# A change to a kernel

A Trainium2 kernel in raw Bass. Each change is traced through the code before it is run; then its result is given, and at the end why.

## The inputs

From the reference program:

~~~python
D_MODEL = 1024
BATCH = 1
SEQ = 256
DEPTH = 2
N_A = DEPTH // 2
N_B = DEPTH - N_A
H_A = 4
DK_A = D_MODEL // H_A
DV_A = 2 * DK_A
WIDTH_A = H_A * DV_A
CHUNK = 128
ROPE_BASE_A = 10000.0
H_B = 16
QK_NOPE = 128
QK_ROPE = 64
V_HEAD = 128
Q_LORA = 768
KV_LORA = 512
WIDTH_B = H_B * V_HEAD
Q_BLOCK = 128
ROPE_BASE_B = 10000.0
IN_A = H_A * DK_A * 2 + WIDTH_A + WIDTH_A
IN_B = Q_LORA + WIDTH_B
DEEPNORM_ALPHA = (2.0 * DEPTH) ** 0.25
DEEPNORM_BETA = (8.0 * DEPTH) ** -0.25
DEPTH_2 = 1
CHUNK_2 = 64
D_RNN = 1024
RNN_BLOCKS = 16
RNN_BLOCK_DIM = D_RNN // RNN_BLOCKS
CONV_WIDTH = 4
LRU_C = 8.0
N_HEADS = 16
N_KV_HEADS = 4
HEAD_DIM = 64
D_ATTN = N_HEADS * HEAD_DIM
D_KV = N_KV_HEADS * HEAD_DIM
IDX_HEADS = 8
IDX_DIM = 64
TOPK_MAX = 256
D_FF = 4 * D_MODEL
N_BRANCHES = 2
EPS = 1e-6
SPLITS = (D_RNN, D_RNN, D_ATTN, D_KV, D_KV, IDX_HEADS * IDX_DIM, IDX_DIM, IDX_HEADS, N_BRANCHES * D_MODEL)
_drawn_inputs = setup_inputs
def setup_inputs(seed=0):
    out = dict(first_inputs(seed))
    for name, value in second_inputs(seed + 1).items():
        if name != "x":
            out[name + "_2"] = value
    return out
def setup_inputs(seed=0):
    import zlib
    import numpy as np
    out = dict(_drawn_inputs(seed))
    spreads = {}
    factors = {'b_q_norm': 8.0,
     'kv_norm': 8.0,
     'norm1_w_2': 3.254,
     'rg_ba_2': 8.0,
     'rg_bx_2': 8.0,
     'q_norm_w_2': 8.0,
     'k_norm_w_2': 8.0,
     'idx_k_norm_w_2': 4.378,
     'gate_b_2': 8.0,
     'norm2_w_2': 3.208}
    for name, (base, spread) in spreads.items():
        noise = np.random.default_rng([zlib.crc32(name.encode()), seed]).standard_normal(out[name].shape)
        drawn = base * np.exp(spread * noise) if base else spread * noise
        out[name] = __import__('jax').numpy.asarray(drawn.astype(out[name].dtype))
    for name, factor in factors.items():
        out[name] = (out[name] * factor).astype(out[name].dtype)
    return out
~~~

## The kernel

This version passes the check below. Parts that the changes do not touch are left out, as marked.

~~~python
import numpy as np
import concourse.bass as bass
from concourse import mybir
F32 = mybir.dt.float32
F32R = mybir.dt.float32r
ACT = mybir.ActivationFunctionType
ALU = mybir.AluOpType
AX = mybir.AxisListType
P = 128
D = 1024
S = 256
NT = S // P
KD = D // P
HA, DKA, DVA = 4, 256, 512
WA = HA * DVA
# ... lines 16 to 19 left out
DOWN = KVL + 2 * ROPE
QC, KC = NOPE + ROPE, NOPE + VH
# ... lines 22 to 27 left out
IDX_SCALE = (float(ID) ** -0.5) * (float(IH) ** -0.5)
NH = HC + HKV + 1
COLUMNS = ("b_q_norm", "kv_norm", "norm1_w_2", "rg_ba_2", "rg_bx_2", "rg_lambda_2", "conv_b_2", "gate_b_2", "norm2_w_2")
COLUMNS_C = (("norm1_w_2", 8), ("norm2_w_2", 8), ("rg_ba_2", 8), ("rg_bx_2", 8), ("rg_lambda_2", 8), ("conv_b_2", 8),
# ... lines 32 to 38 stand in the diff
RL = 5
U_RET, U_AOUT, U_QLAT, U_DOWN, U_PAIR, U_BOUT = 0, 24, 32, 36, 40, 72
U_QKVI, U_RNNX, U_MAIN, U_OATTN, U_WOUT, U_FFIN, U_FFOUT, U_END = 80, 88, 92, 108, 112, 116, 132, 148
TURN = {"a": -2, "qlat": 2, "lat": 5, "h": 5, "hs": 9, "ya": 13, "res": 17}
ROOT = {"ret": 0, "ln0": 4, "qlat": 6, "lat": 7, "ln1": 8, "rms": 10, "heads": 11}
SEMAPHORES = (
    *(f"w_landed{r}" for r in range(RING)), "w_hi", "w_lo", "w_used",
    "x_in0", "x_in1", *(f"w_first{n}" for n in range(2 * FIRST)), "first_hi", "first_lo", "x_hi", "x_lo", "warm_in", "res_x", "ident_in", "ropeA_in", "decay_in", "lnw0_in", "lnw1_in", "tablesB_in", "columns_in", "kw_in",
    "rgw_in", "out0", "out1",
    "v_own", "a_own", "g_own",
    "turned", "turned_hi", "turned_lo", "norm_turned", "norm_hi", "norm_lo", "rs_var", "rs_std",
    "a_raw", "a_sin", "a_rope", "a_scored", "a_sm", "a_v0", "a_v1", "a_inner", "a_o", "a_gate", "a_gated0", "a_gated1",
    "a_oturned", "a_oT_hi", "a_oT_lo",
    "o_prod", "ln_t0", "ln_t1",
    "b_squared", "b_qlat", "b_lat", "b_xr", "b_rotated", "b_kr", "b_gate", "b_scored", "b_pmax", "b_masked", "b_pexp", "b_p",
    "b_pturned", "b_pT", "b_valued", "b_og", "b_oT_hi", "b_oT_lo", "b_qn", "b_cos", "b_sin", "b_qr", "b_kn", "b_v",
    "c_sq", "c_total", "c_h0", "c_h1", "c_drain_a", "c_drain_v", "c_kw_hi", "c_kw_lo", "c_sp_in", "c_sp_exp", "c_zeros",
# ... lines 56 to 62 stand in the diff
        self.engine, self.sem, self.n = engine, sem, 0
    def mark(self, instruction):
        instruction.then_inc(self.sem, 1)
        self.n += 1
    def wait(self):
        self.engine.wait_ge(self.sem, self.n)
# ... lines 69 to 77 left out
class Kernel:
    def __init__(self, nc, d, out):
        self.nc, self.d, self.out = nc, d, out
        self.T, self.V, self.A, self.G, self.SP = nc.tensor, nc.vector, nc.scalar, nc.gpsimd, nc.sync
# ... lines 82 to 85 left out
        self.ps = nc.alloc_psum_tensor("ps", [P, 8, 512], F32)
        self.top = (nc.sbuf_base + 31) // 32 * 32
        self.at = {}
# ... lines 89 to 92 left out
    def place(self, name, shape, dtype=F32, at=None):
        at = self.top if at is None else at
        size = int(np.prod(shape[1:])) * 4
        t = self.nc.alloc_sbuf_tensor_at(name, shape, dtype, offset=at)
        self.top = at + (size + 31) // 32 * 32
        if self.top > self.nc.sbuf_usable_end:
            raise ValueError(f"{name} ends {self.top - self.nc.sbuf_usable_end} bytes after the SBUF")
        self.at[name] = at
        return t
def place_shared(k):
    k.st = k.place("st", [P, NT, 2, 6])
    k.mv = k.place("mv", [P, NT, 2])
    norms = k.place("norms", [P, 4, NT])
    k.rs, k.shift = norms[:, 0, :], norms[:, 3, :]
    k.tmp = [norms[:, 1 + n, :] for n in range(2)]
    k.ident = k.place("ident", [P, P])
    k.top = (k.top + 63) // 64 * 64
    k.raw = [k.place(f"w_raw{r}", [P, SLOT]) for r in range(RING)]
    k.hi = k.place("w_hi_ring", [P, RING, SLOT], F32R)
# ... lines 112 to 117 stand in the diff
    k.a_oT = [k.place("a_oT_hi", [P, WA // P, S], F32R, at=k.phase), k.place("a_oT_lo", [P, WA // P, S], F32R)]
    k.a_raw = k.place("a_qk_raw", [P, 4, S])
    k.a_tcos = k.place("a_tcos", [P, 4, S])
    k.a_tsin = k.place("a_tsin", [P, 4, S])
# ... lines 122 to 133 left out
    k.a_xraw = k.place("a_x_raw", [P, KD, S])
    k.a_warm = k.place("a_warm", [P, 512], F32R, at=k.at["a_o"])
def place_latent(k):
    k.b_oT = [k.place("b_oT_hi", [P, HB, S], F32R, at=k.phase), k.place("b_oT_lo", [P, HB, S], F32R)]
# ... lines 138 to 174 left out
    k.c_columns, k.vec, at = columns, {}, 0
    for name, n in COLUMNS_C:
        k.vec[name], at = columns[:, at:at + n], at + n
# ... lines 178 to 203 left out
    k.c_fr = k.place("c_fr", [P, 4, 2, S])
# ... lines 205 to 209 left out
def sp_program(k):
# ... lines 211 to 226 left out
    k.SP.dma_start(k.res[:, :, :], d["x"][0].rearrange("(t p) n -> p t n", p=P)).then_inc(s["res_x"], 16)
# ... lines 228 to 255 left out
    for t in range(NT):
        k.SP.wait_ge(s["ff_done"], NT + t + 1)
        k.SP.dma_start(k.out[0, t * P:(t + 1) * P, 512:D], k.res[:, t, 512:D]).then_inc(s["out1"], 16)
# ... lines 259 to 266 left out
    k.T.matmul(out, lh, rh, start=start, stop=False, skip_group_check=True)
    k.T.matmul(out, lh, rl, start=False, stop=False, skip_group_check=True)
    return k.T.matmul(out, ll, rh, start=False, stop=stop, skip_group_check=True)
def weights(k, u, nk, cols):
    wait_lo(k, k.T, u)
    return parts(k, u, nk, cols)
def parts(k, u, nk, cols):
    return [z[:, u % RING, 0:nk * cols].rearrange("p (k n) -> p k n", k=nk) for z in (k.hi, k.lo)]
def token_major(k, u, xT, k0, nk, cols, outs, first, last, ready=None):
    wh, wl = weights(k, u, nk, cols)
    for n in range(nk):
        if ready is not None and n % 2 == 0:
            k.T.wait_ge(k.s[ready[0]], ready[1] + (k0 + n) // 2 + 1)
        for t in range(NT):
            x = tuple(z[:, k0 + n, t * P:(t + 1) * P] for z in xT)
            m = mm3(k, outs[t], x, (wh[:, n, :], wl[:, n, :]), first and n == 0, last and n == nk - 1)
    m.then_inc(k.s["w_used"], 1)
def feature_major(k, u, xT, nk, cols, outs, ready=None):
    wh, wl = parts(k, u, nk, cols) if u < FIRST else weights(k, u, nk, cols)
    for part in (range(0, nk // 2), range(nk // 2, nk)):
        for c, out in enumerate(outs):
            for n in part:
                if ready is not None and c == 0 and n % 2 == 0:
                    k.T.wait_ge(k.s[ready[0]], ready[1] + n // 2 + 1)
                if u < FIRST and c == 0 and n % 2 == 0:
                    k.T.wait_ge(k.s["first_lo"], PIECES * u + n // 2 + 1)
# ... lines 293 to 298 stand in the diff
    for _ in range(WARM):
        k.T.matmul(k.ps[:, 7, :], k.hi[:, u % RING, 0:P], k.hi[:, u % RING, 0:512], start=True, stop=True, skip_group_check=True)
def pe_turn_pair(k, name, pair, src, bank):
# ... lines 302 to 305 left out
def pe_turn_first(k, layer, t):
    k.T.wait_ge(k.s[f"ln_t{t}"], 2 * layer + 1)
    for tile in range(4):
        m = k.T.transpose(first_tiles(k, t)[:, tile, :], k.res[:, t, tile * P:(tile + 1) * P], k.ident[:, :])
    m.then_inc(k.s["norm_turned"], 1)
def first_tiles(k, t):
    return k.ps[:, 4:6, :].rearrange("p b (n t s) -> p (b n) t s", n=2, t=NT)[:, :, t, :]
def pe_turn_second(k, layer):
    for t in range(NT):
        k.T.wait_ge(k.s[f"ln_t{t}"], 2 * layer + 2)
    for pair in (2, 3):
# ... lines 317 to 325 stand in the diff
            for n in range(4):
                if (t, b, n) == (0, 1, 2):
                    pe_turn_first(k, layer, 1)
                x = tuple(z[:, n, t * P:(t + 1) * P] for z in k.xT)
                m = mm3(k, k.ps[:, 2 * b + t, 0:cols], x, tuple(z[:, n, :] for z in w[b]), n == 0, False)
            if t == 1:
                m.then_inc(s["w_used"], 1)
                if b == 0:
                    pe_turn_second(k, layer)
def pe_program(k):
    T, s, ps = k.T, k.s, k.ps
    T.wait_ge(s["warm_in"], 1)
    for _ in range(16):
        T.matmul(ps[:, 7, :], k.a_warm[:, 0:P], k.a_warm[:, :], start=True, stop=True, skip_group_check=True)
# ... lines 340 to 350 left out
    T, s, ps = k.T, k.s, k.ps
# ... lines 352 to 385 left out
    T, s = k.T, k.s
# ... lines 387 to 402 left out
def pe_retention_hooks(k):
    T, s = k.T, k.s
    def first():
        T.wait_ge(s["a_oT_lo"], 2 * (HA - 1))
        T.wait_ge(s["a_raw"], 2 * HA)
        T.wait_ge(s["a_sm"], HA)
# ... lines 409 to 416 left out
    return {0: [first], 3: [gates_read], 5: [last_head], 6: [last_split]}
def pe_output(k, layer, u, oT, hooks):
# ... lines 419 to 423 left out
    for hook in hooks.get(6, ()):
        hook()
    w = [weights(k, u + 6 + b, 4, 512) for b in range(2)]
# ... lines 427 to 432 stand in the diff
def pe_latents(k):
    T, s, ps = k.T, k.s, k.ps
    for b in range(2):
        token_major(k, U_QLAT + 2 + b, k.xT, 4, 4, 384, [ps[:, 2 * b + t, 0:384] for t in range(NT)], False, True,
                    ("turned_lo", TURN["a"]))
    T.wait_ge(s["turned_lo"], TURN["a"] + 4)
    for j in range(4):
        wh, wl = weights(k, U_DOWN + j, 2, DOWN)
        for n in range(2):
            first, last = j == 0 and n == 0, j == 3 and n == 1
            for t in range(NT):
                x = tuple(z[:, 2 * j + n, t * P:(t + 1) * P] for z in k.xT)
                mm3(k, ps[:, 4 + t, :], x, (wh[:, n, 0:KVL], wl[:, n, 0:KVL]), first, last)
            x = tuple(z[:, 2 * j + n, :] for z in k.xT)
            m = mm3(k, ps[:, 6, 0:S], (wh[:, n, KVL:DOWN], wl[:, n, KVL:DOWN]), x, first, last)
        m.then_inc(s["w_used"], 1)
# ... lines 449 to 452 left out
    T, s, ps, par = k.T, k.s, k.ps, pair % 2
# ... lines 454 to 468 left out
    T, s, i = k.T, k.s, 2 * pair + h
# ... lines 470 to 475 left out
def pe_values(k, pair, h):
    T, s, par, i = k.T, k.s, pair % 2, 2 * pair + h
# ... lines 478 to 482 left out
    T.matmul(out[:, P:2 * P], k.b_v[:, par, 1, cols], k.b_pT[:, h, 2 * P:3 * P], start=False, stop=True,
             skip_group_check=True).then_inc(s["b_valued"], 1)
def pe_pair(k, pair):
    T, s, ps = k.T, k.s, k.ps
# ... lines 487 to 490 left out
    if pair == 0:
# ... lines 492 to 496 left out
        T.wait_ge(s["turned_lo"], TURN["qlat"] + 3)
# ... lines 498 to 500 left out
    for n in range(2):
        wh, wl = weights(k, u + 1 + n, 3, 2 * QC)
# ... lines 503 to 508 left out
        m.then_inc(s["w_used"], 1)
# ... lines 510 to 513 left out
    else:
        T.wait_ge(s["turned_lo"], TURN["lat"] + 2)
    wh, wl = weights(k, u + 3, 4, 2 * KC)
# ... lines 517 to 526 left out
    m.then_inc(s["w_used"], 1)
# ... lines 528 to 534 left out
    T, s, last = k.T, k.s, HB // 2 - 1
# ... lines 536 to 558 left out
    bank = pe_small_bank(k, i)
# ... lines 560 to 566 left out
    bank = pe_small_bank(k, i)
# ... lines 568 to 571 left out
def pe_recurrence_gates(k, i, n):
    bank = pe_small_bank(k, i)
    k.T.matmul(bank[:, 0:S], k.c_rgw[:, 0, n, :], k.c_xc[:, n, :], start=True, stop=True, skip_group_check=True)
    k.T.matmul(bank[:, S:2 * S], k.c_rgw[:, 1, n, :], k.c_xc[:, n, :], start=False, stop=True,
               skip_group_check=True).then_inc(k.s["small_mm"], 1)
def pe_attention_scores(k, g):
    T, s, ps = k.T, k.s, k.ps
# ... lines 579 to 582 left out
    for r in range(4):
        tile = 4 * (g // 2) + r
        T.matmul(ps[:, 4, r * P:(r + 1) * P], k.c_qT[:, tile, 0:P], k.c_kz[:, g, 0:P], start=r == 0, stop=True,
                 skip_group_check=True)
# ... lines 587 to 590 left out
    T, s, ps = k.T, k.s, k.ps
# ... lines 592 to 595 left out
    for b, bank in enumerate(TURN_BANKS):
# ... lines 597 to 601 left out
    T, s, ps = k.T, k.s, k.ps
# ... lines 603 to 613 left out
    T, s = k.T, k.s
# ... lines 615 to 620 left out
def pe_hybrid(k):
    T, s, ps = k.T, k.s, k.ps
# ... lines 623 to 658 left out
    for n in range(16):
# ... lines 660 to 682 left out
        feature_major(k, U_MAIN + n, k.c_yT if n >= 12 else k.xT, KD, S, halves(ps[:, n % 2, :]))
# ... lines 684 to 693 left out
    for n in range(4):
        feature_major(k, U_OATTN + n, k.c_yT, KD, S, halves(ps[:, n, :]), ("turned_lo", TURN["ya"]) if n == 0 else None)
    for half in range(2):
        T.wait_ge(s["mix_lo"], 2 * half + 2)
# ... lines 698 to 703 stand in the diff
        T.wait_ge(s["res_in"], n // 2 + 1)
# ... lines 705 to 712 stand in the diff
            T.wait_ge(s["ff_lo"], 2 * q + 2)
            token_major(k, U_FFOUT + 8 * b + q, k.c_fT, 4 * q, 4, 512, outs, q == 0, q == 7)
    w = [weights(k, U_FFOUT + 14 + q, 4, 512) for q in range(2)]
    for t in range(NT):
        for n in range(8):
            x = tuple(z[:, 24 + n, t * P:(t + 1) * P] for z in k.c_fT)
            m = mm3(k, outs[t], x, tuple(z[:, n % 4, :] for z in w[n // 4]), False, n == 7)
        m.then_inc(s["ff_half"], 1)
def act_hi(k, u):
# ... lines 722 to 724 left out
    if u >= RING:
        k.A.wait_ge(k.s["w_used"], u - RING + 1)
    k.A.activation(k.hi[:, u % RING, :], k.raw[u % RING][:, :], ACT.Copy).then_inc(k.s["w_hi"], 1)
def act_piece(k, u, n):
    if n % 2 == 0:
        k.A.wait_ge(k.s[f"w_first{2 * u + n // 2}"], 16)
    k.A.activation(k.hi[:, u, piece(n)], k.raw[u][:, piece(n)], ACT.Copy).then_inc(k.s["first_hi"], 1)
def act_turned(k, name, pair, bank, hi, weight=None):
    k.A.wait_ge(k.s["turned"], TURN[name] + pair + 1)
    if weight is None:
        k.A.activation(hi[:, 2 * pair:2 * pair + 2, :], bank.rearrange("p (k s) -> p k s", k=2), ACT.Copy).then_inc(
            k.s["turned_hi"], 1)
        return
    for n in range(2):
# ... lines 739 to 747 stand in the diff
    A, s, d, ps = k.A, k.s, k.d, k.ps
    for n in range(4):
        tiles = slice(2 * n, 2 * n + 2)
        A.wait_ge(s[f"x_in{n // 2}"], 16)
        A.activation(k.xT[0][:, tiles, :], k.a_xraw[:, tiles, :], ACT.Copy).then_inc(s["x_hi"], 1)
# ... lines 753 to 759 left out
    for n, name in enumerate(("ln_g", "ln_b")):
# ... lines 761 to 772 left out
    for n in (2, 3):
        act_turned(k, "a", n, ps[:, 4 + n, :], k.xT[0])
    act_latents(k)
# ... lines 776 to 782 stand in the diff
def act_retention(k, h):
    A, s, ps = k.A, k.s, k.ps
    u = U_RET + 6 * h
# ... lines 786 to 788 left out
    A.wait_ge(s["w_used"], u + 2)
    if h:
        A.wait_ge(s["a_rope"], h)
    for n in range(2):
        A.activation(k.a_raw[:, 2 * n:2 * n + 2, :], ps[:, n, :].rearrange("p (k s) -> p k s", k=2), ACT.Copy).then_inc(s["a_raw"], 1)
# ... lines 794 to 799 left out
    A.wait_ge(s["w_used"], u + 4)
    A.activation(k.a_v[:, 0, :], ps[:, 4, :], ACT.Copy).then_inc(s["a_v0"], 1)
    act_hi(k, u + 4 + AHEAD)
    act_hi(k, u + 5 + AHEAD)
    act_root(k, ROOT["ret"] + h, k.a_tmp)
    A.wait_ge(s["w_used"], u + 6)
# ... lines 806 to 808 left out
def act_turned_head(k, h, banks):
    for n in range(2):
        k.A.wait_ge(k.s["a_oturned"], 2 * h + n + 1)
        k.A.activation(k.a_oT[0][:, 4 * h + 2 * n:4 * h + 2 * n + 2, :], k.ps[:, banks[n], :].rearrange("p (k s) -> p k s", k=2),
                       ACT.Copy).then_inc(k.s["a_oT_hi"], 1)
# ... lines 814 to 828 stand in the diff
        act_hi(k, U_QLAT + n + AHEAD)
        if n >= 2:
            b = n - 2
            A.wait_ge(s["w_used"], U_QLAT + n + 1)
# ... lines 833 to 835 left out
    act_root(k, ROOT["qlat"], k.tmp)
    for n in range(4):
        act_hi(k, U_DOWN + n + AHEAD)
    for n in range(3):
        if n == 0:
            A.wait_ge(s["tablesB_in"], 16 * 5)
        act_turned(k, "qlat", n, ps[:, 1 + n, :], k.b_qlatT[0], k.b_qnorm)
    A.wait_ge(s["w_used"], U_DOWN + 4)
# ... lines 844 to 846 left out
    act_root(k, ROOT["lat"], k.tmp)
def act_exps(k, pair, h):
    A, s, i = k.A, k.s, 2 * pair + h
    A.wait_ge(s["b_pmax"], i + 1)
    for q, cols in enumerate((slice(0, P), slice(P, 3 * P))):
        m = A.activation(k.b_p[:, h, cols], k.b_p[:, h, cols], ACT.Exp, bias=k.b_nmax[:, h, q:q + 1], accum_out=k.b_rsum[:, h, q:q + 1])
    m.then_inc(s["b_pexp"], 1)
def act_pT(k, pair, h):
    A, s, i = k.A, k.s, 2 * pair + h
# ... lines 856 to 858 left out
    A.activation(k.b_pT[:, h, :], k.ps[:, 6, 0:3 * P], ACT.Copy).then_inc(s["b_pT"], 1)
def act_oT(k, pair):
    k.A.wait_ge(k.s["b_og"], pair + 1)
    k.A.activation(k.b_oT[0][:, 2 * pair:2 * pair + 2, :], k.b_og[:, :, :], ACT.Copy).then_inc(k.s["b_oT_hi"], 1)
def act_pair(k, pair):
    A, s, ps, par = k.A, k.s, k.ps, pair % 2
    u = U_PAIR + 4 * pair
    act_hi(k, u + AHEAD)
    A.wait_ge(s["w_used"], u + 1)
# ... lines 868 to 877 left out
    A.wait_ge(s["w_used"], u + 3)
    A.activation(k.b_qn[:, par, :, :], ps[:, 1, :].rearrange("p (h s) -> p h s", h=2), ACT.Copy).then_inc(s["b_qn"], 1)
# ... lines 880 to 886 left out
    A.wait_ge(s["w_used"], u + 4)
    A.activation(k.b_kn[:, par, :, :], ps[:, 3, :].rearrange("p (h s) -> p h s", h=2), ACT.Copy).then_inc(s["b_kn"], 1)
def act_attention_output(k):
    A, s, d, last = k.A, k.s, k.d, HB // 2 - 1
# ... lines 891 to 909 left out
    A, s = k.A, k.s
# ... lines 911 to 917 left out
def act_hybrid(k):
    A, s, ps, vec = k.A, k.s, k.ps, k.vec
# ... lines 920 to 924 left out
    for n in range(1, 8):
        act_hi(k, U_QKVI + n + AHEAD)
        if n == 1:
            A.wait_ge(s["c_total"], 1)
            for b in range(2):
                cols = slice(b * 512, (b + 1) * 512)
                A.activation(k.c_h[:, 1, cols], k.res[:, 1, cols], ACT.Copy, scale=k.rs[:, 1:2]).then_inc(s["c_h1"], 1)
# ... lines 932 to 944 left out
        A.wait_ge(s["w_used"], U_QKVI + n + 1)
        bank, root = ps[:, 2 * (b % 2), :], k.rs[:, 0:1]
# ... lines 947 to 954 left out
        if b == 1:
# ... lines 956 to 961 left out
            A.activation(k.c_kw[0][:, :, :], k.c_kw_raw[:, :, :], ACT.Copy).then_inc(s["c_kw_hi"], 1)
# ... lines 963 to 969 left out
    for n in range(4):
# ... lines 971 to 982 left out
        A.wait_ge(s["w_used"], U_RNNX + n + 1)
        for c in range(2):
            tile = 2 * n + c
            m = A.activation(k.c_xc[:, tile, :], ps[:, n, c * S:(c + 1) * S], ACT.Identity, bias=vec["conv_b_2"][:, tile:tile + 1],
                             scale=vec["conv_w_2"][:, 24 + tile:25 + tile])
        m.then_inc(s["c_conv0"], 1)
    for n in range(16):
# ... lines 990 to 1005 left out
        elif n == 5:
            k.a_own.wait()
            A.activation(k.c_rr[:, :, :], k.c_rr[:, :, :], ACT.Sqrt).then_inc(s["rec_root"], 1)
        elif n == 9:
            A.wait_ge(s["rec_y"], 1)
            A.activation(k.c_yT[0][:, :, :], k.c_gel[:, :, :], ACT.Copy).then_inc(s["rec_yhi"], 1)
        if n >= 8 and n % 2 == 0:
            act_attention_pT(k, (n - 8) // 2)
        bank = ps[:, n % 2, :]
        if n < 12:
            A.wait_ge(s["w_used"], U_MAIN + n + 1)
        if n < 4:
            A.activation(k.c_gel[:, 2 * n:2 * n + 2, :], bank.rearrange("p (k s) -> p k s", k=2), ACT.Gelu_apprx_tanh).then_inc(s["gelu"], 1)
        elif n < 12:
            half, t0 = (n - 4) // 4, 2 * (n % 4)
            if n == 8:
                A.wait_ge(s["rec_scan"], KD)
# ... lines 1023 to 1028 left out
    A.wait_ge(s["w_used"], U_OATTN)
    for n in range(4):
        act_turned(k, "ya", n, ps[:, 4 + n, :], k.c_yT[0])
    for n in range(4):
        act_hi(k, U_OATTN + n + AHEAD)
        A.wait_ge(s["mix_sum"], n + 1)
        A.activation(k.xT[0][:, 2 * n:2 * n + 2, :], k.c_g0[:, 2 * n:2 * n + 2, :], ACT.Copy, scale=0.5).then_inc(s["mix_hi"], 1)
# ... lines 1036 to 1038 left out
    A, s, hn, bank = k.A, k.s, k.vec["head_norms"], k.ps[:, 4 + i % 4, :]
# ... lines 1040 to 1054 left out
def act_index_scores(k, i, hd):
    A, s = k.A, k.s
# ... lines 1057 to 1059 left out
    A.activation(k.c_rl[:, hd % RL, :], k.ps[:, 4 + i % 4, 0:3 * P], ACT.Relu).then_inc(s["small_read"], 1)
def act_recurrence_gates(k, i, n):
    A, s, bank = k.A, k.s, k.ps[:, 4 + i % 4, :]
    A.wait_ge(s["small_mm"], i + 1)
    A.activation(k.c_rr[:, n, :], bank[:, 0:S], ACT.Sigmoid, bias=k.vec["rg_ba_2"][:, n:n + 1])
    A.activation(k.c_ig[:, n, :], bank[:, S:2 * S], ACT.Sigmoid, bias=k.vec["rg_bx_2"][:, n:n + 1]).then_inc(s["small_read"], 1)
def head_scale(k, g):
    first = 8 * (g // 2) + g % 2
    return k.c_qs[:, :, first:first + 7:2]
def act_attention_exps(k, g):
    A, s = k.A, k.s
# ... lines 1071 to 1073 left out
    for r in range(4):
        for q, cols in enumerate(QCOLS):
            m = A.activation(k.c_p[:, r, cols], k.c_p[:, r, cols], ACT.Exp, bias=k.c_smx[:, q, r:r + 1],
                             scale=head_scale(k, g)[:, q, r:r + 1], accum_out=k.c_ssum[:, q, r:r + 1])
    m.then_inc(s["sc_exp"], 1)
def act_attention_pT(k, g):
    A, s = k.A, k.s
    pT = k.c_pT[:, :, :].rearrange("p r n -> p (r n)")
    for b, bank in enumerate(TURN_BANKS):
        A.wait_ge(s["pt_mm"], 3 * g + b + 1)
        if g and b == 0:
            A.wait_ge(s["val_mm"], g)
        A.activation(pT[:, b * 512:(b + 1) * 512], k.ps[:, bank, :], ACT.Copy).then_inc(s["pt_in"], 1)
# ... lines 1087 to 1093 stand in the diff
    for n in range(16):
        act_hi(k, U_FFIN + n + AHEAD)
# ... lines 1096 to 1102 stand in the diff
        act_hi(k, U_FFOUT + n + AHEAD)
def dve_lo(k, u):
    if u >= U_END:
        return
    k.V.wait_ge(k.s["w_hi"], u + 1 - FIRST)
    k.V.tensor_tensor(k.lo[:, u % RING, :], k.raw[u % RING][:, :], k.hi[:, u % RING, :].bitcast(F32), ALU.subtract).then_inc(
        k.s["w_lo"], 1)
def dve_piece(k, u, n):
    k.V.wait_ge(k.s["first_hi"], PIECES * u + n + 1)
    k.V.tensor_tensor(k.lo[:, u, piece(n)], k.raw[u][:, piece(n)], k.hi[:, u, piece(n)].bitcast(F32), ALU.subtract).then_inc(
        k.s["first_lo"], 1)
def dve_turned(k, name, pair, bank, xT, weight=None):
    k.V.wait_ge(k.s["turned_hi"], TURN[name] + pair + 1)
    hi, lo = xT
    if weight is None:
        tiles = slice(2 * pair, 2 * pair + 2)
        k.V.tensor_tensor(lo[:, tiles, :], bank.rearrange("p (k s) -> p k s", k=2), hi[:, tiles, :].bitcast(F32),
                          ALU.subtract).then_inc(k.s["turned_lo"], 1)
        return
    for n in range(2):
        tile = 2 * pair + n
        m = k.V.scalar_tensor_tensor(lo[:, tile, :], bank[:, n * S:(n + 1) * S], weight[:, tile:tile + 1],
                                     hi[:, tile, :].bitcast(F32), ALU.mult, ALU.subtract)
    m.then_inc(k.s["turned_lo"], 1)
def dve_root(k, i, var, out, eps, tmp, scale=1.0, meanwhile=None):
    V, own = k.V, k.v_own
    V.tensor_scalar(tmp[0], var, scale, eps, ALU.mult, ALU.add).then_inc(k.s["rs_var"], 1)
    if meanwhile:
        meanwhile()
    V.wait_ge(k.s["rs_std"], i + 1)
    own.mark(V.reciprocal(out, tmp[1]))
    own.wait()
    own.mark(V.tensor_tensor(tmp[1], out, out, ALU.mult))
    own.wait()
    own.mark(V.tensor_tensor(tmp[1], tmp[1], tmp[0], ALU.mult))
    own.wait()
    own.mark(V.tensor_scalar(tmp[1], tmp[1], -0.5, 1.5, ALU.mult, ALU.add))
    own.wait()
    own.mark(V.tensor_tensor(out, out, tmp[1], ALU.mult))
    own.wait()
def dve_program(k):
    V, s, ps = k.V, k.s, k.ps
    V.memset(k.a_warm[:, :].bitcast(F32), 0.0).then_inc(s["warm_in"], 1)
    for n in range(4):
        tiles = slice(2 * n, 2 * n + 2)
        V.wait_ge(s["x_hi"], n + 1)
        V.tensor_tensor(k.xT[1][:, tiles, :], k.a_xraw[:, tiles, :], k.xT[0][:, tiles, :].bitcast(F32), ALU.subtract).then_inc(s["x_lo"], 1)
# ... lines 1150 to 1170 left out
    V.wait_ge(s["columns_in"], 16)
# ... lines 1172 to 1174 left out
def dve_retention(k, h):
    V, s, ps, own = k.V, k.s, k.ps, k.v_own
# ... lines 1177 to 1188 left out
    own.wait()
    V.tensor_tensor(qk[:, 0::2, :], tcos[:, 0::2, :], tsin[:, 1::2, :], ALU.subtract)
    V.tensor_tensor(qk[:, 1::2, :], tcos[:, 1::2, :], tsin[:, 0::2, :], ALU.add).then_inc(s["a_rope"], 1)
# ... lines 1192 to 1199 left out
    V.wait_ge(s["w_used"], u + 4)
# ... lines 1201 to 1206 left out
    own.wait()
    for t in range(NT):
        own.mark(V.bn_aggr(k.a_mv[:, t, :], k.a_st[:, t, :]))
    own.wait()
# ... lines 1211 to 1223 left out
def dve_layer_norm(k, layer, u, weight=None):
    V, s, own, lnw = k.V, k.s, k.v_own, k.lnw[layer]
    var, std, rs = k.tmp[0], k.tmp[1], k.rs
    cols = [slice(b * 512, (b + 1) * 512) for b in range(2)]
    def add(t, b):
        r = k.res[:, t, cols[b]]
        if t == 0:
            V.wait_ge(s["o_prod"], 2 * layer + b + 1)
        else:
            V.wait_ge(s["w_used"], u + 7 + b)
        own.mark(V.scalar_tensor_tensor(r, r, ALPHA, k.ps[:, 2 * b + t, :], ALU.mult, ALU.add))
        own.wait()
        own.mark(V.bn_stats(k.st[:, t, b, :], r))
    def variance(t):
# ... lines 1238 to 1244 stand in the diff
    def root(t):
        col = slice(t, t + 1)
        V.wait_ge(s["rs_std"], ROOT[f"ln{layer}"] + t + 1)
        own.mark(V.reciprocal(rs[:, col], std[:, col]))
# ... lines 1249 to 1268 stand in the diff
    add(0, 0)
    add(0, 1)
    variance(0)
# ... lines 1272 to 1281 stand in the diff
    scale(1, 0)
    centre(0, 1)
    centre(1, 1)
    first(1)
    scale(0, 1)
    scale(1, 1)
def dve_latents(k):
    V, s, ps, own = k.V, k.s, k.ps, k.v_own
# ... lines 1290 to 1294 left out
    own.mark(V.tensor_tensor(k.b_sq2[:, :, 0], k.b_sq[:, :, 0], k.b_sq[:, :, 1], ALU.add))
    own.wait()
    dve_root(k, ROOT["qlat"], k.b_sq2[:, :, 0], k.rs[:, :], 1e-6, k.tmp, 1.0 / QL)
    for b in range(2):
        for t in range(NT):
            m = V.tensor_scalar(k.b_qlat[:, t, b * 384:(b + 1) * 384], ps[:, 2 * b + t, 0:384], k.rs[:, t:t + 1], None, ALU.mult)
# ... lines 1301 to 1311 left out
def dve_key_rotary(k):
    V, s, ps, own = k.V, k.s, k.ps, k.v_own
# ... lines 1314 to 1317 left out
    own.wait()
# ... lines 1319 to 1322 left out
def dve_softmax(k, pair, h):
    V, s, ps, own, i = k.V, k.s, k.ps, k.v_own, 2 * pair + h
# ... lines 1325 to 1337 left out
    own.wait()
# ... lines 1339 to 1342 left out
    V, s = k.V, k.s
# ... lines 1344 to 1348 left out
def dve_pair(k, pair):
    V, s, ps, par = k.V, k.s, k.ps, pair % 2
# ... lines 1351 to 1360 left out
    V.wait_ge(s["w_used"], u + 3)
# ... lines 1362 to 1373 left out
    V.wait_ge(s["w_used"], u + 4)
# ... lines 1375 to 1387 left out
def dve_softplus8(k):
    V, own, s = k.V, k.v_own, k.s
    lam, (t, e, q) = k.vec["rg_lambda_2"], k.c_lam
    def then(instruction):
        own.mark(instruction)
        own.wait()
    then(V.tensor_scalar(t, lam, -1.0, None, ALU.mult))
    V.tensor_tensor(e, t, lam, ALU.min).then_inc(s["c_sp_in"], 1)
    V.wait_ge(s["c_sp_exp"], 1)
    then(V.tensor_scalar(t, e, 2.0, None, ALU.add))
    then(V.reciprocal(q, t))
    then(V.tensor_tensor(e, e, q, ALU.mult))
    then(V.tensor_tensor(t, e, e, ALU.mult))
    then(V.tensor_scalar(q, t, 1.0 / 17.0, None, ALU.mult))
    for n in (15.0, 13.0, 11.0, 9.0, 7.0, 5.0, 3.0):
        then(V.scalar_tensor_tensor(q, q, 1.0 / n, t, ALU.add, ALU.mult))
    then(V.scalar_tensor_tensor(q, q, 1.0, e, ALU.add, ALU.mult))
    then(V.tensor_scalar(t, lam, -1.0, 0.0, ALU.mult, ALU.max))
    then(V.scalar_tensor_tensor(t, q, 2.0, t, ALU.mult, ALU.add))
    then(V.tensor_scalar(k.c_hlam8, t, 4.0, None, ALU.mult))
    then(V.tensor_scalar(k.c_nlam8, t, -8.0, None, ALU.mult))
def dve_hybrid(k):
    V, s, ps, own, vec = k.V, k.s, k.ps, k.v_own, k.vec
# ... lines 1411 to 1416 left out
    own.wait()
    dve_root(k, ROOT["rms"], k.c_squares[:, 0, :], k.rs[:, :], 1e-6, k.tmp, 1.0 / D)
    V.sem_inc(s["c_total"], 1)
    for n in range(1, 8):
        dve_lo(k, U_QKVI + n + AHEAD)
        if n == 1:
            for b in range(2):
                cols = slice(b * 512, (b + 1) * 512)
                V.tensor_scalar(k.c_h[:, 0, cols], k.res[:, 0, cols], k.rs[:, 0:1], None, ALU.mult).then_inc(s["c_h0"], 1)
        elif n >= 6:
            for c in range(2):
                dve_turned(k, "hs", 2 * (n - 6) + c, ps[:, HS_BANKS[n - 6][c], :], k.xT, vec["norm1_w_2"])
        b, half = QKVI[n]
        if half == 0:
            continue
        V.wait_ge(s["w_used"], U_QKVI + n + 1)
        bank, root = ps[:, 2 * (b % 2) + 1, :], k.rs[:, 1:2]
# ... lines 1434 to 1440 left out
        m.then_inc(s["c_drain_v"], 1)
        if b == 2:
            V.wait_ge(s["c_sq"], 2)
# ... lines 1444 to 1454 stand in the diff
        own.mark(V.reduce_sum(hs[:, t, HC:NH], k.c_hk[:, t, :].rearrange("p (h n) -> p h n", n=DC), AX.X))
    own.wait()
    flat = [z[:, :, :].rearrange("p t n -> p (t n)") for z in (hs, hr, *k.c_ht)]
    dve_root(k, ROOT["heads"], flat[0], flat[1], 1e-6, flat[2:], 1.0 / DC)
# ... lines 1459 to 1468 left out
    for n in range(16):
        if n >= 9 and n % 2:
            dve_attention_values(k, (n - 9) // 2)
        if n >= 12:
            t = slice(2 * (n - 12), 2 * (n - 12) + 2)
            V.wait_ge(s["w_used"], U_MAIN + n + 1)
            V.wait_ge(s["g_tanh"], 4)
            V.scalar_tensor_tensor(k.c_g0[:, t, :], k.c_g0[:, t, :], 1.0, ps[:, n % 2, :].rearrange("p (k s) -> p k s", k=2),
                                   ALU.add, ALU.mult).then_inc(s["g_mixed"], 1)
# ... lines 1478 to 1490 left out
        elif n == 4:
# ... lines 1492 to 1495 left out
            V.scalar_tensor_tensor(k.c_ig[:, :, :], k.c_aa[:, :, :], 1.0, k.c_ig[:, :, :], ALU.add, ALU.mult).then_inc(s["rec_sum"], 1)
# ... lines 1497 to 1502 left out
        if n == 6:
            V.wait_ge(s["rec_u"], 1)
            for c in range(KD):
                V.tensor_tensor_scan(k.c_rr[:, c, :], k.c_aa[:, c, :], k.c_ig[:, c, :], 0.0, ALU.mult, ALU.add).then_inc(s["rec_scan"], 1)
# ... lines 1507 to 1509 left out
    for n in range(4):
        dve_lo(k, U_OATTN + n + AHEAD)
        t = slice(2 * n, 2 * n + 2)
        V.wait_ge(s["w_used"], U_OATTN + n + 1)
# ... lines 1514 to 1516 left out
        own.wait()
        V.tensor_tensor(k.c_g0[:, t, :], k.c_g0[:, t, :], k.c_g1[:, t, :], ALU.add).then_inc(s["mix_sum"], 1)
        V.wait_ge(s["mix_hi"], n + 1)
        V.scalar_tensor_tensor(k.xT[1][:, t, :], k.c_g0[:, t, :], 0.5, k.xT[0][:, t, :].bitcast(F32), ALU.mult,
                               ALU.subtract).then_inc(s["mix_lo"], 1)
    for n in range(4):
        dve_lo(k, U_WOUT + n + AHEAD)
        if n >= 2:
            b = n - 2
            V.wait_ge(s["w_used"], U_WOUT + n + 1)
# ... lines 1527 to 1529 left out
            m.then_inc(s["res_in"], 1)
def dve_conv(k, n):
    V, own, cw = k.V, k.v_own, k.vec["conv_w_2"]
    V.wait_ge(k.s["c_conv0"], n + 1)
    for shift in (1, 2, 3):
# ... lines 1535 to 1541 left out
        if shift < 3:
            own.wait()
    m.then_inc(k.s["c_conv"], 1)
def dve_index_scores(k, hd):
    V, s = k.V, k.s
# ... lines 1547 to 1557 left out
def dve_select(k, first, last):
    V, own, isc, wk, m8 = k.V, k.v_own, k.c_isc, k.c_wk, k.c_m8
    if first == 0:
# ... lines 1561 to 1563 left out
        own.wait()
# ... lines 1565 to 1567 left out
    for step in range(first, last):
        src = wk if step else isc
        own.wait()
        for q, n in WIDTHS:
            own.mark(V.max(m8[:, q, :], src[:, q, 0:n]))
        if step < TOPK // 8 - 1:
            own.wait()
            for q, n in WIDTHS:
                own.mark(V.match_replace(out=wk[:, q, 0:n], in_to_replace=m8[:, q, :], in_values=src[:, q, 0:n], imm_value=-3.0e38))
def dve_selected_ties(k):
    V, own, isc, wk, m8, eqs, cum, cnt = k.V, k.v_own, k.c_isc, k.c_wk, k.c_m8, k.c_eqs, k.c_cum, k.c_cnt
    own.wait()
# ... lines 1580 to 1582 left out
    own.wait()
# ... lines 1584 to 1586 left out
def dve_selection_bias(k):
    V, own, wk, eqs, cum, cnt = k.V, k.v_own, k.c_wk, k.c_eqs, k.c_cum, k.c_cnt
    own.wait()
    for q, n in WIDTHS:
        own.mark(V.scalar_tensor_tensor(eqs[:, q, 0:n], cum[:, q, 0:n], cnt[:, q:q + 1], eqs[:, q, 0:n], ALU.is_le, ALU.mult))
    own.wait()
    for q, n in WIDTHS:
        own.mark(V.tensor_tensor(wk[:, q, 0:n], wk[:, q, 0:n], eqs[:, q, 0:n], ALU.add))
    own.wait()
# ... lines 1596 to 1598 left out
def dve_attention_scores(k, g):
    V, s, ps, own, isc = k.V, k.s, k.ps, k.v_own, k.c_isc
# ... lines 1601 to 1606 left out
    V.tensor_tensor(q0, ps[:, 4, :].rearrange("p (r n) -> p r n", r=4), isc[:, 0:1, 0:P].broadcast_to([P, 4, P]), ALU.add)
    for half in range(2):
        m = V.tensor_tensor(q1[:, 2 * half:2 * half + 2, :], ps[:, 5 + half, :].rearrange("p (k s) -> p k s", k=2),
                            isc[:, 1:2, 0:S].broadcast_to([P, 2, S]), ALU.add)
# ... lines 1611 to 1614 left out
    own.wait()
    V.scalar_tensor_tensor(k.c_smx[:, :, :], k.c_smx[:, :, :], -1.0, head_scale(k, g), ALU.mult, ALU.mult).then_inc(s["sc_max"], 1)
def dve_attention_values(k, g):
    V, s = k.V, k.s
# ... lines 1619 to 1623 left out
        m = V.tensor_tensor(k.c_ya[:, q, g * 4 * DC:(g + 1) * 4 * DC].rearrange("p (r n) -> p r n", r=4),
                            k.ps[:, 7, 4 * q * DC:4 * (q + 1) * DC].rearrange("p (r n) -> p r n", r=4),
                            k.c_inverse[:, g % 2, q, :].unsqueeze(2).broadcast_to([P, 4, DC]), ALU.mult)
    m.then_inc(s["c_out"], 1)
# ... lines 1628 to 1643 stand in the diff
            dve_lo(k, U_FFOUT + 8 * b + q + AHEAD)
        for t in range(NT):
            if b == 0:
                V.wait_ge(s["w_used"], U_FFOUT + 8)
            else:
                V.wait_ge(s["ff_half"], t + 1)
            r = k.res[:, t, b * 512:(b + 1) * 512]
            V.scalar_tensor_tensor(r, ps[:, 4 + 2 * b + t, :], k.rs[:, t:t + 1], r, ALU.mult, ALU.add).then_inc(s["ff_done"], 1)
# ... lines 1652 to 1656 left out
def pool_program(k):
# ... lines 1658 to 1669 left out
    for pair in range(HB // 2):
# ... lines 1671 to 1680 left out
        G.tensor_tensor(k.b_qr[:, pair % 2, :], k.b_xc[:, :], k.b_xs[:, :], ALU.add).then_inc(s["b_qr"], 1)
    pool_oT(k, HB // 2 - 1)
    pool_hybrid(k)
def pool_hybrid(k):
# ... lines 1685 to 1694 left out
    G.wait_ge(s["rec_scan"], KD)
# ... lines 1696 to 1699 left out
    for n in range(16):
        G.wait_ge(s["ff_hi"], n + 1)
        G.tensor_tensor(k.c_fT[1][:, 2 * n:2 * n + 2, :], k.c_fr[:, n % 4, :, :], k.c_fT[0][:, 2 * n:2 * n + 2, :].bitcast(F32),
                        ALU.subtract).then_inc(s["ff_lo"], 1)
    for t in range(NT):
        G.wait_ge(s["ff_done"], t + 1)
        G.dma_start(k.out[0, t * P:(t + 1) * P, 0:512], k.res[:, t, 0:512]).then_inc(s["out0"], 16)
# ... lines 1707 to 1718 left out
def layout(inputs):
# ... lines 1720 to 1724 left out
    at = np.cumsum([HA * DKA, HA * DKA, WA])
# ... lines 1726 to 1769 left out
    return np.arange(S, dtype=f)[None, :] * inv[:, None]
# ... lines 1771 to 1803 left out
~~~

## The check

Each version is built for the chip and then run in the instruction-level simulator with its race detector on. The run must end, and the outputs must be finite and agree with the reference within bounds. A version can fail by a data race, a semaphore race, a deadlock, NaN or inf, wrong values, a read of memory that it has not written, or a refusal by the build. The simulator fills memory that was never written with NaN and refuses most reads of bytes that still belong to an earlier tile.

## Change 1, to the kernel above

~~~diff
--- before.py
+++ after.py
@@ -32,7 +32,7 @@
              ("conv_w_2", 32), ("gate_b_2", 16), ("head_norms", 3))
 RING = 4
 SLOT = 2048
-WARM = 5
+WARM = 3
 AHEAD = 3
 FIRST = 2
 PIECES = 4
@@ -56,7 +56,7 @@
     "c_ikw_mm", "c_ikw", "c_heads", "c_conv0", "c_conv", "small_mm", "small_read", "ix_acc", "selected",
     "rec_ix", "rec_exp", "rec_root", "rec_sum", "rec_u", "rec_scan", "rec_y", "rec_yhi", "rec_ylo", "gelu", "g_tanh",
     "g_mixed", "sc_mm", "sc_in", "sc_max", "sc_exp", "sc_inv", "pt_mm", "pt_in", "val_mm", "c_out",
-    "mix_sum", "mix_hi", "mix_lo", "res_in", "ff_relu", "ff_sq", "ff_hi", "ff_lo", "ff_half", "ff_done",
+    "mix_sum", "mix_hi", "mix_lo", "res_in", "ff_part", "ff_sum", "ff_sq", "ff_hi", "ff_lo", "ff_half", "ff_done",
 )
 class Order:
     def __init__(self, engine, sem):
@@ -112,6 +112,8 @@
     k.lo = k.place("w_lo_ring", [P, RING, SLOT], F32R)
     k.res = k.place("res", [P, NT, D])
     k.xT = [k.place("xT_hi", [P, KD, S], F32R), k.place("xT_lo", [P, KD, S], F32R)]
+    k.xw = k.place("xw", [P, KD, 2, S], F32R, at=k.at["xT_hi"])
+    k.xwT = [k.xw[:, :, n, :] for n in range(2)]
     k.phase = k.top
 def place_retention(k):
     k.top = k.phase
@@ -293,6 +295,19 @@
                 w = tuple(z[:, n, c * P:(c + 1) * P] for z in (wh, wl))
                 m = mm3(k, out, w, tuple(z[:, n, :] for z in xT), n == 0 and c % 2 == 0, n == nk - 1)
     m.then_inc(k.s["w_used"], 1)
+def feature_wide(k, u, xw, outs, ready=None):
+    wh, wl = weights(k, u, KD, S)
+    for part in (range(0, KD // 2), range(KD // 2, KD)):
+        for n in part:
+            if ready is not None and n % 2 == 0:
+                k.T.wait_ge(k.s["turned_lo"], ready + n // 2 + 1)
+            for c, out in enumerate(outs):
+                k.T.matmul(out, wh[:, n, c * P:(c + 1) * P], xw[:, n, :, :].rearrange("p a s -> p (a s)"), start=n == 0, stop=False,
+                           skip_group_check=True)
+            for c, out in enumerate(outs):
+                m = k.T.matmul(out[:, 0:S], wl[:, n, c * P:(c + 1) * P], xw[:, n, 0, :], start=False, stop=n == KD - 1,
+                               skip_group_check=True)
+    m.then_inc(k.s["w_used"], 1)
 def halves(*banks):
     return [b[:, n * S:(n + 1) * S] for b in banks for n in range(2)]
 def keep_warm(k, u):
@@ -317,9 +332,9 @@
         pe_turn_pair(k, "", pair, lambda t, c: k.res[:, t, c * P:(c + 1) * P], k.ps[:, 4 + pair, :])
 def pe_first_units(k, layer, u, cols):
     T, s = k.T, k.s
-    pe_turn_first(k, layer, 0)
     w = [weights(k, u + b, 4, cols) for b in range(2)]
-    keep_warm(k, u)
+    if layer:
+        keep_warm(k, u)
     for t in range(NT):
         T.wait_ge(s["norm_lo"], 2 * layer + t + 1)
         for b in range(2):
@@ -427,6 +442,8 @@
     for t in range(NT):
         for b in range(2):
             for n in range(4):
+                if (t, b, n) == (1, 1, 2):
+                    pe_turn_first(k, layer, 0)
                 x = tuple(z[:, 12 + n, t * P:(t + 1) * P] for z in oT)
                 m = mm3(k, k.ps[:, 2 * b + t, :], x, tuple(z[:, n, :] for z in w[b]), False, n == 3)
             m.then_inc(k.s["o_prod"] if t == 0 else k.s["w_used"], 1)
@@ -698,6 +715,8 @@
         for b in range(2):
             token_major(k, U_WOUT + 2 * half + b, k.xT, 4 * half, 4, 512, [ps[:, 4 + 2 * b + t, :] for t in range(NT)],
                         half == 0, half == 1)
+def ff_bank(n):
+    return 2 * ((n + 2) % 4)
 def pe_feed_forward(k):
     T, s, ps = k.T, k.s, k.ps
     for n in range(4):
@@ -705,8 +724,9 @@
         pe_turn_pair(k, "res", n, lambda t, c: k.res[:, t, c * P:(c + 1) * P], ps[:, n, :])
     for n in range(16):
         if n >= 4:
-            T.wait_ge(s["ff_relu"], n - 3)
-        feature_major(k, U_FFIN + n, k.xT, KD, S, halves(ps[:, n % 4, :]), ("turned_lo", TURN["res"]) if n == 0 else None)
+            T.wait_ge(s["ff_sum"], n - 3)
+        feature_wide(k, U_FFIN + n, k.xw, [ps[:, ff_bank(n) + c, :] for c in range(2)], TURN["res"] if n == 0 else None)
+    T.wait_ge(s["ff_sum"], 14)
     for b in range(2):
         outs = [ps[:, 4 + 2 * b + t, :] for t in range(NT)]
         for q in range(8 - 2 * b):
@@ -739,9 +759,9 @@
         tile = 2 * pair + n
         m = k.A.activation(hi[:, tile, :], bank[:, n * S:(n + 1) * S], ACT.Copy, scale=weight[:, tile:tile + 1])
     m.then_inc(k.s["turned_hi"], 1)
-def act_root(k, i, tmp):
+def act_root(k, i, tmp, scale=1.0):
     k.A.wait_ge(k.s["rs_var"], i + 1)
-    k.A.activation(tmp[1], tmp[0], ACT.Sqrt).then_inc(k.s["rs_std"], 1)
+    k.A.activation(tmp[1], tmp[0], ACT.Sqrt, scale=scale).then_inc(k.s["rs_std"], 1)
 def act_dma(k, sem, dst, src):
     k.A.dma_start(dst, src).then_inc(k.s[sem], 16)
 def act_program(k):
@@ -776,7 +796,6 @@
     for pair in range(HB // 2):
         act_pair(k, pair)
     act_attention_output(k)
-    A.wait_ge(s["columns_in"], 16)
     act_layer_norm(k, 1, k.vec["norm1_w_2"])
     act_hybrid(k)
     act_feed_forward(k)
@@ -814,15 +833,15 @@
 def act_layer_norm(k, layer, weight=None):
     A, s = k.A, k.s
     for t in range(NT):
-        act_root(k, ROOT[f"ln{layer}"] + t, [z[:, t:t + 1] for z in k.tmp])
+        act_root(k, ROOT[f"ln{layer}"] + t, [z[:, t:t + 1] for z in k.tmp], -1.0)
         A.wait_ge(s["norm_turned"], 2 * layer + t + 1)
         hi, bank = k.xT[0][:, 0:4, t * P:(t + 1) * P], first_tiles(k, t)
         if weight is None:
-            m = A.activation(hi, bank, ACT.Copy)
-        else:
-            for n in range(4):
-                m = A.activation(hi[:, n, :], bank[:, n, :], ACT.Copy, scale=weight[:, n:n + 1])
-        m.then_inc(s["norm_hi"], 1)
+            A.activation(hi, bank, ACT.Copy).then_inc(s["norm_hi"], 4)
+            continue
+        A.wait_ge(s["columns_in"], 16)
+        for n in range(4):
+            A.activation(hi[:, n, :], bank[:, n, :], ACT.Copy, scale=weight[:, n:n + 1]).then_inc(s["norm_hi"], 1)
 def act_latents(k):
     A, s, ps = k.A, k.s, k.ps
     for n in range(4):
@@ -1087,7 +1106,7 @@
 def act_feed_forward(k):
     A, s, ps = k.A, k.s, k.ps
     for n in range(4):
-        act_turned(k, "res", n, ps[:, n, :], k.xT[0], k.vec["norm2_w_2"])
+        act_turned(k, "res", n, ps[:, n, :], k.xwT[0], k.vec["norm2_w_2"])
     for t in range(NT):
         m = A.activation(k.c_junk2[:, t, :], k.res[:, t, :], ACT.Square, accum_out=k.c_squares[:, 0, t:t + 1])
     m.then_inc(s["c_sq"], 1)
@@ -1096,7 +1115,7 @@
         A.wait_ge(s["w_used"], U_FFIN + n + 1)
         if n >= 4:
             A.wait_ge(s["ff_lo"], n - 3)
-        A.activation(k.c_fr[:, n % 4, :, :], ps[:, n % 4, :].rearrange("p (k s) -> p k s", k=2), ACT.Relu).then_inc(s["ff_relu"], 1)
+        A.activation(k.c_fr[:, n % 4, :, :], ps[:, ff_bank(n):ff_bank(n) + 2, S:2 * S], ACT.Copy).then_inc(s["ff_part"], 1)
         A.wait_ge(s["ff_sq"], n + 1)
         A.activation(k.c_fT[0][:, 2 * n:2 * n + 2, :], k.c_fr[:, n % 4, :, :], ACT.Copy).then_inc(s["ff_hi"], 1)
     for n in range(16):
@@ -1238,7 +1257,7 @@
         own.wait()
         own.mark(V.bn_aggr(k.mv[:, t, :], k.st[:, t, :, :].rearrange("p a b -> p (a b)")))
         own.wait()
-        V.tensor_scalar(var[:, t:t + 1], k.mv[:, t, 1:2], 1.0, 1e-5, ALU.mult, ALU.add).then_inc(s["rs_var"], 1)
+        V.tensor_scalar(var[:, t:t + 1], k.mv[:, t, 1:2], -4.0, -4e-5, ALU.mult, ALU.add).then_inc(s["rs_var"], 1)
     def centre(t, b):
         r = k.res[:, t, cols[b]]
         own.mark(V.scalar_tensor_tensor(r, r, k.mv[:, t, 0:1], lnw[:, 0, cols[b]], ALU.subtract, ALU.mult))
@@ -1249,20 +1268,19 @@
         own.wait()
         own.mark(V.tensor_scalar(std[:, col], rs[:, col], rs[:, col], var[:, col], ALU.mult, ALU.mult))
         own.wait()
-        own.mark(V.tensor_scalar(std[:, col], std[:, col], -0.5, 1.5, ALU.mult, ALU.add))
-        own.wait()
-        own.mark(V.tensor_tensor(rs[:, col], rs[:, col], std[:, col], ALU.mult))
+        own.mark(V.scalar_tensor_tensor(rs[:, col], std[:, col], 3.0, rs[:, col], ALU.add, ALU.mult))
     def scale(t, b):
         r = k.res[:, t, cols[b]]
         own.wait()
         V.scalar_tensor_tensor(r, r, rs[:, t:t + 1], lnw[:, 1, cols[b]], ALU.mult, ALU.add).then_inc(s[f"ln_t{t}"], 1)
     def first(t):
-        V.wait_ge(s["norm_hi"], 2 * layer + t + 1)
         (hi, lo), bank = (z[:, 0:4, t * P:(t + 1) * P] for z in k.xT), first_tiles(k, t)
         if weight is None:
+            V.wait_ge(s["norm_hi"], 8 * layer + 4 * t + 4)
             m = V.tensor_tensor(lo, bank, hi.bitcast(F32), ALU.subtract)
         else:
             for n in range(4):
+                V.wait_ge(s["norm_hi"], 8 * layer + 4 * t + n + 1)
                 m = V.scalar_tensor_tensor(lo[:, n, :], bank[:, n, :], weight[:, n:n + 1], hi[:, n, :].bitcast(F32), ALU.mult,
                                            ALU.subtract)
         m.then_inc(s["norm_lo"], 1)
@@ -1272,10 +1290,10 @@
     V.wait_ge(s[f"lnw{layer}_in"], 32)
     centre(0, 0)
     root(0)
+    scale(0, 0)
     add(1, 0)
-    scale(0, 0)
+    first(0)
     add(1, 1)
-    first(0)
     variance(1)
     centre(1, 0)
     root(1)
@@ -1444,11 +1462,11 @@
             for t in range(NT):
                 own.mark(V.reduce_sum(k.c_hs[:, t, 0:HC], k.c_junk[:, t, :].rearrange("p (h n) -> p h n", n=DC), AX.X))
         if b == 1:
-            dve_softplus8(k)
-            own.mark(V.tensor_scalar(vec["gate_b_2"], vec["gate_b_2"], 0.5, None, ALU.mult))
             V.wait_ge(s["c_kw_hi"], 1)
             V.tensor_tensor(k.c_kw[1][:, :, :], k.c_kw_raw[:, :, :], k.c_kw[0][:, :, :].bitcast(F32), ALU.subtract).then_inc(
                 s["c_kw_lo"], 1)
+            dve_softplus8(k)
+            own.mark(V.tensor_scalar(vec["gate_b_2"], vec["gate_b_2"], 0.5, None, ALU.mult))
     V.wait_ge(s["c_sq"], 3)
     hs, hr = k.c_hs, k.c_hr
     for t in range(NT):
@@ -1628,16 +1646,18 @@
 def dve_feed_forward(k):
     V, s, ps, own = k.V, k.s, k.ps, k.v_own
     for n in range(4):
-        dve_turned(k, "res", n, ps[:, n, :], k.xT, k.vec["norm2_w_2"])
+        dve_turned(k, "res", n, ps[:, n, :], k.xwT, k.vec["norm2_w_2"])
     V.wait_ge(s["c_sq"], 4)
     own.mark(V.tensor_scalar(k.c_squares[:, 1, :], k.c_squares[:, 0, :], 1.0 / D, 1e-6, ALU.mult, ALU.add))
     own.wait()
     own.mark(V.reciprocal(k.rs[:, :], k.c_squares[:, 1, :]))
     for n in range(16):
         dve_lo(k, U_FFIN + n + AHEAD)
-        V.wait_ge(s["ff_relu"], n + 1)
         fr = k.c_fr[:, n % 4, :, :]
-        V.tensor_tensor(fr, fr, fr, ALU.mult).then_inc(s["ff_sq"], 1)
+        V.wait_ge(s["ff_part"], n + 1)
+        V.tensor_tensor(fr, fr, ps[:, ff_bank(n):ff_bank(n) + 2, 0:S], ALU.add).then_inc(s["ff_sum"], 1)
+        V.wait_ge(s["ff_sum"], n + 1)
+        V.scalar_tensor_tensor(fr, fr, 0.0, fr, ALU.max, ALU.mult).then_inc(s["ff_sq"], 1)
     own.wait()
     for b in range(2):
         for q in range(8):
~~~

### Trace

1. Hunks in order.
- WARM 5 to 3: fewer filler matmuls into bank 7.
- Semaphores: ff_relu replaced by ff_part, ff_sum.
- xw [P,8,2,256] F32R placed over xT_hi and xT_lo; xwT views.
- feature_wide: new matmuls, 512 and 256 columns, two banks per unit.
- pe_first_units: pe_turn_first(layer,0) removed, keep_warm only for layer 1.
- pe_output: pe_turn_first(layer,0) inserted at (t,b,n)=(1,1,2); banks 4,5.
- ff_bank(n); pe_feed_forward waits on ff_sum.
- act_root gains scale; columns_in wait moves; norm_hi counts 4 per tile.
- act_feed_forward writes xwT[0] and copies the upper PSUM halves.
- dve_layer_norm: variance, root, first waits, call order.
- dve_hybrid: c_kw_lo before dve_softplus8.
- dve_feed_forward: xwT, add, relu-square.

2. Placement. xT_hi is 8·256·4 = 8192 bytes, xT_lo follows with 8192; xw is 16384 at xT_hi, so `self.top` ends where it did. Before the feed forward, xT is last read by the WOUT matmuls. The xw writes wait `turned`, raised by transposes after `res_in`, which follows `w_used >= U_WOUT + n + 1`. pe_turn_pair's middle is left out. All of xw is written by act_turned and dve_turned for pairs 0..3, and PE waits `turned_lo >= 17 + n//2 + 1`, which implies hi.

3. Root arithmetic. var' = -4v with v = var+1e-5; Sqrt(-1·var') = 2√v; rs = r/2 with r = 1/√v. std = rs²·var' = -r²v; (3 - r²v)·r/2 = r(1.5 - 0.5r²v), the same Newton step. scale() opens with own.wait(). Other act_root calls keep scale 1.0.

4. Deadlock in the layer norm? PE at (1,1,2) waits `ln_t0 >= 2*layer+1`. DVE runs add(0,0), add(0,1) on o_prod (t=0, already issued), variance, centre, root(0) needing ACT act_root, then scale(0,0), which raises ln_t0. No add(1,·) stands before it. ACT's act_hi calls before act_layer_norm(k,1) wait `w_used >= u - 3`: with AHEAD 3, processing output unit u+6 converts u+9 and waits w_used >= u+6. That value comes from unit u+5, and the value that add(1,0) waits for, u+7+0, from the (1,0) group; both are issued before (1,1,2). So ACT reaches act_root without the stalled group, if the omitted loops follow this pattern. DVE's dve_lo for u+9 needs only that act_hi. ACT then waits norm_turned, which PE raises right after ln_t0; first(0) waits norm_hi; add(1,1) waits u+8, raised when PE finishes (1,1). The cycle does not close on the printed lines.

5. norm_hi counts. Layer 0 (weight None): +4 per tile gives 4, 8; waits 8·0+4t+4 = 4, 8. Layer 1: +1 four times per tile, 9..12 and 13..16; waits 8+4t+n+1 = 9..12, 13..16. The counts agree.

6. Bank conflict in first(t), layer 1? first_tiles is banks 4:6 rearranged "p b (n t s) -> p (b n) t s": tile 0,1 lie in bank 4, tile 2,3 in bank 5. ACT reads bank[:,0], increments to 9, then reads bank[:,1], also bank 4. DVE waits only for 9 and reads bank[:,0] in bank 4, all 128 partitions. Nothing orders DVE's read of tile 0 after ACT's read of tile 1. The Trainium skill, PSUM — Partial Sum Buffer, states that any two engines on one bank and quadrant at once collide, reads against reads and disjoint columns included. Before the change DVE waited for all four copies. Likewise n=2: DVE waits 11 and reads bank 5 while ACT reads tile 3 in bank 5. act_layer_norm(k,1,norm1_w_2) passes a weight; the DVE call is left out, but lo must use the same weight, so the per-n branch runs. This is an unordered same-bank pair of engines.

7. Earlier transposes into banks 4,5. Outstanding writes go to banks 2b+t, that is 0..3, so no overlap with accumulation. Earlier readers of 4,5: retention hooks wait a_oT_lo and last_split at hook 6, before the final loop; the move is only a few matmuls earlier and past every hook. pe_turn_first(layer,1) waits ln_t1, which follows first(0) on DVE, and PE waits norm_lo for t=0 before it. The transposes read res[:,0,0:512] after scale(0,0), and no later write in the norm touches that range.

8. Moved scale(0,0). add(1,0) then writes res[:,1], a separate region. first(0) writes xT lo; xT's last PE readers precede the output product, whose o_prod was awaited. keep_warm writes bank 7 only.

9. columns_in. ACT now waits inside the weighted branch before the first read of weight; act_root reads no column. Later uses in act_hybrid follow in queue order.

10. feature_wide flags. Banks: n=0 gives 4,5; n=1 6,7; n=2 0,1; n=3 2,3; n=4 4,5. Each out is a whole bank; start at n==0 clears it and writes 512 columns: [wh·xh | wh·xl]; wl·xh adds into 0:256. One group per bank. Sum of halves gives the three mm3 terms. Output c covers features c·128, matching c_fr[:, slot, c, :].

11. Bank reuse. n=0,1 write banks 4..7, earlier read by DVE before res_in, which PE awaited. n=2 writes banks 0,1, read by act_turned and dve_turned; PE waited turned_lo up to 21 in unit 0. n=4 waits ff_sum >= 1: DVE read unit 0's banks, after ACT's ff_part. n=15 waits 12, banks 2,3 of unit 11. FFOUT writes banks 4..7, last used by units 12 and 13; `ff_sum >= 14` covers both. ACT reads the upper halves, DVE reads the lower halves after ff_part, so those two are sequential. ACT's unit n+1 is in other banks.

12. c_fr. ACT writes slot n%4 after ff_lo >= n-3; DVE adds after ff_part, waits ff_sum n+1 for its own read-after-write, then max(fr,0)·fr = relu². ACT reads after ff_sq. One PSUM input per DVE instruction. Deadlock check: DVE's dve_lo(u+3) precedes ff_part n; ACT's act_hi(u+3) waits w_used u; PE unit n needs ff_sum n-3, all earlier.

13. c_kw_lo move. It touches c_kw and c_kw_raw only and waits c_kw_hi; ACT raises c_kw_hi at b==1, and its Exp for c_sp_in sits in left-out lines. If ACT waited c_sp_in before c_kw_hi a cycle would form; those lines are not printed.

14. Weighing. Values, counts and feed-forward banks close. The one fault shown by printed lines is step 6: DVE and ACT reading bank 4, then bank 5, unordered in layer 1. Both accesses are reads of disjoint bytes, and the Trainium skill does not say whether the simulator's detector reports such a pair; by the stated hardware rule it is a collision. The forecast is a PSUM bank conflict, with a pass as the main alternative and the hidden ordering of step 13 a lesser risk.

Verdict before the run: it fails with a data race (chance of passing: 42 in 100).

### Result

The version failed with a data race.

~~~text
PsumBankConflict: PSUM bank conflict (core 0): DVE READ(ps) and the earlier Activation READ(ps) both use PSUM bank 4, partitions 0-31, and nothing orders them: the earlier instruction is Activation instruction #243 and engine DVE is only synchronized with Activation instructions through #242.
Prior Instruction I-6952 : ACT Activation out=[dt.float32r@xT_hi_60_set+256:[[2048, 128], [1, 128]]] in=[dt.float32@ps_set+2304:[[4096, 128], [1, 128]], 0, dt.float32@c_columns_127_set+1:[[99, 128], [1, 1]], 0] func=ActivationFunctionType.Copy  update:S[norm_hi]++1
Current Instruction I-8282 : DVE TensorScalarPtr wait:S[norm_hi]>=9 out=[dt.float32r@xT_lo_61_set:[[2048, 128], [1, 128]]] in=[dt.float32@ps_set+2048:[[4096, 128], [1, 128]], dt.float32@c_columns_127_set:[[99, 128], [1, 1]], dt.float32@xT_hi_60_set:[[2048, 128], [1, 128]]] op0=AluOpType.mult reverse0=False op1=AluOpType.subtract reverse1=False apply_transpose=False is_tensor_scalar_addr=False is_scalar_tensor_tensor=True is_tensor_tensor_scan=False negate_second_output=False 
~~~

## Trying a fix

Step 6 found it: `DVE` at `norm_hi>=9` is synchronized only through `Activation` #242, while #243, tile 1's copy (`ps_set+2304`), also reads bank 4. Bank 5 has the same slip at 11. Waits must cover each two-tile bank: 10, 10, 12, 12, then 14, 14, 16, 16.

~~~diff
--- before.py
+++ after.py
@@ -1281,5 +1281,5 @@
         else:
             for n in range(4):
-                V.wait_ge(s["norm_hi"], 8 * layer + 4 * t + n + 1)
+                V.wait_ge(s["norm_hi"], 8 * layer + 4 * t + 2 * (n // 2) + 2)
                 m = V.scalar_tensor_tensor(lo[:, n, :], bank[:, n, :], weight[:, n:n + 1], hi[:, n, :].bitcast(F32), ALU.mult,
                                            ALU.subtract)
~~~

Both `ACT` reads of a bank now complete before `DVE` touches it, while bank 5 may still be copied as `DVE` reads bank 4. No wait exceeds the four increments of its tile, and no copy needs `norm_lo` of the same tile, so no new cycle arises. The main risk was hidden: the moved `c_kw_hi` wait could form a cycle with `c_sp_in` in left-out lines, and the wide feed forward has not been reached. A pass is likelier. Chance of passing: 77 in 100.

The patched version passed the check.

The run confirms the per-bank waits: the check passes, though the patched version was not run on a chip. The patch cures the fault, and the waits at odd `n` repeat the count already reached. It gives up the overlap of VectorE's subtraction for one tile with ScalarE's copy of the other in the same bank, and keeps the overlap between banks 4 and 5. The wide feed forward and the moved `c_kw_lo` passed with the rest; no run tested them alone.

## Why change 1 failed

The rule comes from the Trainium skill, PSUM — Partial Sum Buffer: two engines must not use one bank and quadrant together, reads included. Before the change, `m.then_inc(s["norm_hi"], 1)` stood after the loop, so VectorE waited for all four copies. On a chip (not run), by that page, an overlap raises `PSUM_COLLISION` and can give the readers wrong data.

The trace in hindsight. Step 6 decided it. The result settles step 14's doubt: the detector reports reads of disjoint columns in one bank. Step 6's second pair, in bank 5, was not reported; the patched version orders it as well. That version differs from the failing one only in this wait, so the cycle feared in step 13 does not form in the simulator. Steps 2, 4 and 13 rested on left-out lines and said so, as did step 6 for the weight; step 7's "last_split at hook 6" relied on hook bodies that are left out, without saying so.

To carry over. When one wait on a group of PSUM reads is split into per-tile waits between ScalarE and VectorE, map each tile to its bank and check that the released engine does not enter a bank and quadrant the other is still reading. Disjoint columns and read-only access do not make that safe.
